# A change to a kernel

A Trainium2 kernel in Tile for eight cores. Each change is traced through the code before it is run; then its result is given, and at the end why.

## The inputs

From the reference program:

~~~python
D_MODEL = 1024
BATCH = 1
SEQ = 256
DEPTH = 1
RET_HEADS = 8
RET_DK = 64
RET_DV = 128
RET_CHUNK = 128
DIFF_HEADS = 8
DIFF_DK = 64
DIFF_DV = 2 * DIFF_DK
Q_BLOCK = 128
EPS = 1e-6
RET_QK = RET_HEADS * RET_DK
RET_V = RET_HEADS * RET_DV
DIFF_QK = DIFF_HEADS * 2 * DIFF_DK
DIFF_V = DIFF_HEADS * DIFF_DV
IN_SPLITS = (RET_QK, RET_QK, RET_V, RET_V, DIFF_QK, DIFF_QK, DIFF_V, DIFF_V, D_MODEL, D_MODEL)
N_IN = 2 * RET_QK + 2 * RET_V + 2 * DIFF_QK + 2 * DIFF_V + 2 * D_MODEL
DEPTH_2 = 2
N_A = DEPTH_2 // 2
N_B = DEPTH_2 - N_A
N_HEADS = 16
HEAD_DIM = D_MODEL // N_HEADS
D_FF = 2816
CONV_WIDTH = 31
RMS_EPS = 1e-6
LN_EPS = 1e-5
HALF_STEP = 0.5
_drawn_inputs = setup_float32
def setup_float32(seed=0):
    out = dict(first_inputs(seed))
    for name, value in second_inputs(seed + 1).items():
        if name != "x":
            out[name + "_2"] = value
    return out
def setup_float32(seed=0):
    import zlib
    import numpy as np
    out = dict(_drawn_inputs(seed))
    spreads = {}
    factors = {'ret_norm_g': 8.0,
     'diff_q_norm_g': 8.0,
     'diff_k_norm_g': 8.0,
     'diff_lq1': 200.0,
     'diff_lk1': 46.352,
     'diff_lq2': 8.0,
     'diff_lk2': 8.0,
     'diff_sub_norm_g': 8.0,
     'ffn1_norm_2': 5.305,
     'mix_norm_2': 4.666,
     'ffn2_norm_2': 6.256,
     'conv_b_pw1_2': 32.222,
     'conv_b_dw_2': 22.959,
     'conv_ln_g_2': 19.764,
     'conv_ln_b_2': 39.9,
     'conv_b_pw2_2': 28.198,
     'kv_norm_2': 18.5,
     'final_norm_2': 25.778}
    for name, (base, spread) in spreads.items():
        noise = np.random.default_rng([zlib.crc32(name.encode()), seed]).standard_normal(out[name].shape)
        drawn = base * np.exp(spread * noise) if base else spread * noise
        out[name] = __import__('jax').numpy.asarray(drawn.astype(out[name].dtype))
    for name, factor in factors.items():
        out[name] = (out[name] * factor).astype(out[name].dtype)
    return out
def setup_inputs():
    return {k: jnp.asarray(v).astype(jnp.bfloat16) for k, v in setup_float32(0).items()}
~~~

## The kernel

This version passes the check below. Parts that the changes do not touch are left out, as marked.

~~~python
import math
import ml_dtypes
import numpy as np
import concourse.bass as bass
from concourse import mybir
ALL = ("core_a", "core_b", "hbm")
BF = mybir.dt.bfloat16
F16 = mybir.dt.float16
F32 = mybir.dt.float32
OP = mybir.AluOpType
AF = mybir.ActivationFunctionType
AX = mybir.AxisListType
# ... lines 13 to 34 left out
def _tables():
# ... lines 36 to 41 left out
    rtab = np.zeros((8, 128, 256), np.float16)
    btab = np.zeros((8, 128, 256), ml_dtypes.bfloat16)
# ... lines 44 to 55 left out
R_DW, R_F1, R_MIX, R_F2, R_KV, R_FIN, R_BP2, R_BDW, R_LNG, R_LNB, R_BA, R_BG = (
    0, 31, 47, 63, 79, 87, 95, 103, 104, 105, 106, 107)
NV = 108
def kernel(tc, ins, outs):
    nc = tc.nc
    out = outs[0]
    V, S, T, G = nc.vector, nc.scalar, nc.tensor, nc.gpsimd
# ... lines 63 to 71 left out
    ):
        def W(shape, dt, name):
            return wp.tile(shape, dt, name=name)
        ov_next = [0, 0]
        def O(shape, dt, name, late=0):
            size = int(np.prod(shape[1:])) * mybir.dt.size(dt)
            off = ov_next[late]
            ov_next[late] = off + (size + 31) // 32 * 32
            return ov.tile(shape, dt, name=name, offset=off)
        def psA(shape, dt=F32):
            return pp.tile(shape, dt, name="psA", tag="A", bufs=3)
        def psB(shape, dt=F32):
            return pp.tile(shape, dt, name="psB", tag="B", bufs=3)
        def psC(shape, dt=F32):
            return pp.tile(shape, dt, name="psC", tag="C", bufs=2)
        pid = nc.sync.partition_id()
# ... lines 88 to 96 left out
        def vrow(tile_, r, n, src, eng=nc.gpsimd, cols=slice(0, 128)):
            eng.dma_start(out=tile_[r:r + n, cols], in_=src)
        for off in (0, 64):
# ... lines 100 to 115 left out
        vrow(vec, R_LNB, 1, ins["conv_ln_b_2"][:, :])
        w_in = ins["w_in"]
        def wcols(tile_ap, src, off, n, mul=128):
            nc.sync.dma_start(
                out=tile_ap,
                in_=src[:, bass.ds(pid * mul + off, n)].rearrange("(k p) c -> p k c", p=128),
            )
        w_qk_r = O([128, 8, 128], BF, "w_qk_r")
        w_qkd = O([128, 8, 256], BF, "w_qkd")
        w_v = O([128, 8, 256], BF, "w_v")
        w_gt = O([128, 8, 256], BF, "w_gt")
        w_mg = O([128, 8, 256], BF, "w_mg")
# ... lines 128 to 133 left out
        rtab = W([128, 256], F16, "rtab")
        btab = W([128, 256], BF, "btab")
        nc.sync.dma_start(out=btab[:], in_=d_btab[bass.ds(pid, 1), :, :].rearrange("a p c -> p (a c)"))
        nc.sync.dma_start(out=rtab[:], in_=d_rtab[bass.ds(pid, 1), :, :].rearrange("a p c -> p (a c)"))
        xo = W([32, 1024], BF, "xo")
        for t in range(2):
            nc.sync.dma_start(out=xo[16 * t:16 * t + 16, :], in_=ins["x"][0, bass.ds(pid * 16 + 128 * t, 16), :])
        wcols(w_gt[:, :, 0:128], w_in[0], 2048, 128)
        wcols(w_gt[:, :, 128:256], w_in[0], 6144, 128)
        wcols(w_mg[:, :, 0:128], w_in[0], 7168, 128)
        wcols(w_mg[:, :, 128:256], w_in[0], 8192, 128)
        w_ro = O([128, 8, 128], BF, "w_ro")
        w_do = O([128, 8, 128], BF, "w_do")
        nc.sync.dma_start(out=w_ro[:], in_=ins["ret_w_o"][0].rearrange("(k p) c -> p k c", p=128))
        nc.sync.dma_start(out=w_do[:], in_=ins["diff_w_o"][0].rearrange("(k p) c -> p k c", p=128))
        w_out = W([128, 1024], BF, "w_out")
        nc.sync.dma_start(out=w_out[:], in_=ins["w_out"][0])
        vrow(vec, R_BA, 1, ins["conv_b_pw1_2"][:, bass.ds(pid * 128, 128)], nc.sync)
        vrow(vec, R_BG, 1, ins["conv_b_pw1_2"][:, bass.ds(pid * 128 + 1024, 128)], nc.sync)
        pending = []
        def later(dst, src):
            pending.append((dst, src))
        def release(after=None):
            if pending:
                dst, src = pending.pop(0)
                ld = nc.sync.dma_start(out=dst, in_=src)
                if after is not None:
                    tc.add_manual_dep(
# ... lines 162 to 170 stand in the diff
            wd = mk([128, 3, 1024], BF, f"wd_{nm}{i}")
# ... lines 172 to 201 stand in the diff
        sel = cst[:, 384:400]
        nc.scalar.preload_act_table_set("natural_log_exp_and_others")
        ident16 = W([128, 128], F16, "ident16")
        rev16 = W([128, 128], F16, "rev16")
        ident32 = W([128, 128], F32, "ident32")
        V.tensor_copy(ident32[:], identb)
        V.tensor_copy(ident16[:], identb)
        V.tensor_copy(rev16[:], rev)
        ones32 = W([128, 128], F32, "ones32")
        onesb = W([128, 128], BF, "onesb")
        zeros = W([128, 256], F32, "zeros")
        V.memset(ones32[:], 1.0)
        V.memset(onesb[:], 1.0)
        V.memset(zeros[:], 0.0)
        gn = W([128, 8], F32, "gn")
        vc0 = W([128, NE], F32, "vc0")
        vc = W([128, NV], F32, "vc")
        def vcol(dst, src, n):
            vps = psC([128, 128], BF)
            T.transpose(vps[:, 0:n], src[0:n, :], identb[0:n, 0:n])
            V.tensor_copy(dst[:], vps[:, 0:n])
        vcol(gn, vecn, 8)
# ... lines 224 to 245 stand in the diff
        lo = O([128, 8, 256], F16, "lo")
        for c4 in range(2):
            xp = psA([128, 4, 256], BF)
            for c in range(4):
                for t in range(2):
                    T.transpose(xp[:, c, 128 * t:128 * t + 128], xt[:, t, 128 * (4 * c4 + c):128 * (4 * c4 + c) + 128], identb)
            for c in range(4):
                k = 4 * c4 + c
                S.activation(hi[:, k, :], xp[:, c, :], AF.Copy, scale=gn[:, k:k + 1])
                V.scalar_tensor_tensor(lo[:, k, :], xp[:, c, :], gn[:, k:k + 1], hi[:, k, :], op0=OP.mult, op1=OP.subtract)
        var1 = W([128, 2], F32, "var1")
        V.tensor_scalar(var1[:], ss[:], 1.0 / 1024, 1e-6, op0=OP.mult, op1=OP.add)
        rtok = W([128, 2], F32, "rtok")
        V.tensor_copy(rtok[:], var1[:])
        rsqrt_(rtok[:], [128, 2], "x")
        epsv = W([128, 2], F32, "epsv")
        V.tensor_scalar(epsv[:], var1[:], 64e-6, None, op0=OP.mult)
        dg = W([128, 2, 128], F32, "dg")
        for t in range(2):
            V.tensor_scalar(dg[:, t, :], identb, rtok[:, t:t + 1], None, op0=OP.mult)
        ssb = psC([128, 256])
        T.matmul(ssb[:], lhsT=ones32[:], rhs=dg[:].rearrange("p t c -> p (t c)"), start=True, stop=True)
        rstd1 = W([128, 256], F32, "rstd1")
        V.tensor_copy(rstd1[:], ssb[:])
        xres = [W([128, 8, 16], F32, f"xres{t}") for t in range(2)]
        xop = psC([128, 8, 32], BF)
        for c in range(8):
            T.transpose(xop[:, c, :], xo[:, 128 * c:128 * c + 128], identb[0:32, 0:32])
        for t in range(2):
            V.tensor_copy(xres[t][:], xop[:, :, 16 * t:16 * t + 16])
# ... lines 276 to 280 left out
        lps = psC([128, 2])
        T.matmul(lps[:], lhsT=ones32[:], rhs=lp[:, 0:2], start=True, stop=True)
        S.activation(lp[:, 2:4], lps[:], AF.Exp)
        lam = W([128, 1], F32, "lam")
        V.scalar_tensor_tensor(lam[:], lp[:, 2:3], 0.2, lp[:, 3:4], op0=OP.add, op1=OP.subtract)
        gcol = W([128, 8], F32, "gcol")
        V.tensor_scalar(gcol[:, 0:1], vc0[:, R_RET:R_RET + 1], math.sqrt(128.0), None, op0=OP.mult)
        V.tensor_scalar(gcol[:, 1:2], vc0[:, R_SUB:R_SUB + 1], 0.8 * math.sqrt(128.0), None, op0=OP.mult)
        V.tensor_scalar(gcol[:, 2:3], vc0[:, R_KG:R_KG + 1], 8.0, None, op0=OP.mult)
        def proj(ps, w, cols, rhs_list):
            n = len(rhs_list) * 8
            i = 0
            for rhs in rhs_list:
                for c in range(8):
                    T.matmul(ps, lhsT=w[:, c, cols], rhs=rhs[:, c, :], start=(i == 0), stop=(i == n - 1))
                    i += 1
        full = slice(0, 128)
        qkh = W([128, 2, 256], F16, "qkh")
        qkl = W([128, 2, 256], F16, "qkl")
        zqk, rq = [], []
        for t in range(2):
            pz = psA([128, 256])
            i = 0
            for src in (hi, lo):
                for c in range(8):
                    T.matmul(pz[:], lhsT=src[:, c, 128 * t:128 * t + 128], rhs=w_qkd[:, c, :], start=(i == 0), stop=(i == 15))
                    i += 1
            sq = sp.tile([128, 4, 64], F32, name="sq")
            S.activation(sq[:].rearrange("p a b -> p (a b)"), pz[:], AF.Square)
            rr = sp.tile([128, 4], F32, name="rr")
            V.tensor_reduce(rr[:], sq[:], axis=AX.X, op=OP.add)
            V.tensor_scalar(rr[:], rr[:], epsv[:, t:t + 1], None, op0=OP.add)
            rsqrt_(rr[:], [128, 4], "q")
            zn = sp.tile([128, 4, 64], F32, name="zn")
            V.tensor_tensor(zn[:], pz[:].rearrange("p (a b) -> p a b", b=64), rr[:].unsqueeze(2).to_broadcast([128, 4, 64]), op=OP.mult)
            pzt = psB([128, 2, 128])
            for j in range(2):
                T.transpose(pzt[:, j, :], zn[:, 2 * j:2 * j + 2, :].rearrange("p a b -> p (a b)"), ident32[:])
            cols = slice(128 * t, 128 * t + 128)
            for j, g_ in enumerate((vc0[:, R_QG:R_QG + 1], gcol[:, 2:3])):
                S.activation(qkh[:, j, cols], pzt[:, j, :], AF.Copy, scale=g_)
                V.scalar_tensor_tensor(qkl[:, j, cols], pzt[:, j, :], g_, qkh[:, j, cols], op0=OP.mult, op1=OP.subtract)
        pr = psA([128, 256])
        proj(pr[:], w_qk_r, full, [hi])
        qr = W([64, 256], F16, "qr")
        kr = W([64, 256], F16, "kr")
        V.tensor_tensor(qr[:], pr[0:64, :], rstd1[0:64, :], op=OP.mult)
        V.tensor_tensor(kr[:], pr[64:128, :], rstd1[64:128, :], op=OP.mult)
        vv = W([128, 2, 256], F16, "vv")
        for t in range(2):
            pv = psA([128, 256])
# ... lines 332 to 337 stand in the diff
            for j in range(2):
                pg = psA([128, 256])
                proj(pg[:], w_, slice(128 * j, 128 * j + 128), [hi])
                gg = sp.tile([128, 256], F32, name="gg")
                V.tensor_tensor(gg[:], pg[:], rstd1[:], op=OP.mult)
                tg = sp.tile([128, 256], F32, name="tg")
                V.tensor_scalar(tg[:], gg[:], -80.0, None, op0=OP.max)
                S.activation(tg[:], tg[:], AF.Exp, scale=-1.0)
                S.activation(tg[:], tg[:], AF.Ln, bias=1.0)
                if dst is sg:
                    S.activation(tg[:], tg[:], AF.Exp, scale=-1.0)
# ... lines 349 to 354 stand in the diff
        for j in range(31):
            G.tensor_scalar(diag[:, j, :], identb, vc[:, R_DW + j:R_DW + j + 1], 0.5, op0=OP.mult, op1=OP.mult)
        shared = []
        def X(shape, dt, name):
            t = W(shape, dt, name)
            shared.append(t)
            return t
        ago = [X([128, 8, 256], F16, f"ago{t}") for t in range(2)]
        NK = 7
        rsb2 = [[[X([128, 512], F16, f"rsb{i}_{t}_{h}") for h in range(2)] for t in range(2)] for i in range(2)]
        agb2 = [[X([128, 8, 128], F16, f"agb{i}_{t}") for t in range(2)] for i in range(2)]
        rst2 = [[X([128, 8, 16], F32, f"rst{i}_{t}") for t in range(2)] for i in range(2)]
        rsb = [rsb2[i % 2] for i in range(NK)]
        agb = [agb2[i % 2] for i in range(NK)]
        rst = [rst2[i % 2] for i in range(NK)]
        agk = [X([128, 8, 128], F16, f"agk{t}") for t in range(2)]
        lnb = [X([128, 8, 2], F32, f"lnb{t}") for t in range(2)]
# ... lines 372 to 398 stand in the diff
                def gained(j, hs):
# ... lines 400 to 497 stand in the diff
                    for c in range(8):
                        T.matmul(py[:, j, :], lhsT=w[:, c, :], rhs=ago[t][:, c, 128 * j:128 * j + 128], start=(c == 0), stop=(c == 7))
                mm = sp.tile([128, 2, 128], F32, name="mm")
# ... lines 501 to 576 stand in the diff
                    for c in range(8):
# ... lines 578 to 606 stand in the diff
                    for b in range(nb):
# ... lines 608 to 648 stand in the diff
                for c in range(8):
                    eng = nc.sync if c % 2 == 0 else nc.scalar
                    eng.dma_start(
# ... lines 652 to 654 stand in the diff
~~~

## The check

Each version is built for the chip and then run in the instruction-level simulator with its race detector on. The run must end, and the outputs must be finite and agree with the reference within bounds. A version can fail by a data race, a semaphore race, a deadlock, NaN or inf, wrong values, a read of memory that it has not written, or a refusal by the build. The simulator fills memory that was never written with NaN and refuses most reads of bytes that still belong to an earlier tile. Tile gives a tile its slot at its first write; tiles of one tag take their slots in the order in which the code first writes them, while other ready work may be reordered; a deadlock over slots is found when the kernel is built.

## Change 1, to the kernel above

~~~diff
--- before.py
+++ after.py
@@ -162,9 +162,9 @@
                         ld.ins,
                         after.ins.name,
                         mybir.DependencyInfo(mybir.DependencyClass.Sync, mybir.DependencyReason.DATA),
-                        reason="load behind an exchange",
+                        reason="load in a gap between exchanges",
                     )
-        def load_ffn(nm, i, n0=0):
+        def load_ffn(nm, i):
             mk = (lambda *a: O(*a, late=1)) if i else W
             wg = mk([128, 8, 352], BF, f"wg_{nm}{i}")
             wu = mk([128, 8, 352], BF, f"wu_{nm}{i}")
@@ -172,30 +172,30 @@
             for w_, src in ((wg, ins[f"{nm}_w_gate_2"]), (wu, ins[f"{nm}_w_up_2"])):
                 for k in range(2):
                     later(w_[:, 4 * k:4 * k + 4, :], src[i, 512 * k:512 * k + 512, :].rearrange("(k p) c -> p k c", p=128))
-            later(wd[:, 0:2, :], ins[f"{nm}_w_down_2"][i, 0:256, :].rearrange("(k p) c -> p k c", p=128))
+            for k in range(2):
+                later(wd[:, k, :], ins[f"{nm}_w_down_2"][i, 128 * k:128 * k + 128, :])
             later(wd[0:96, 2, :], ins[f"{nm}_w_down_2"][i, 256:352, :])
-            for _ in range(n0):
-                release()
             return wg, wu, wd
+        def latercols(dst, src, off, n):
+            for k in range(2):
+                rows = slice(512 * k, 512 * k + 512)
+                sl_ = src[rows, :] if off is None else src[rows, bass.ds(pid * n + off, n)]
+                later(dst[:, 4 * k:4 * k + 4, :], sl_.rearrange("(k p) c -> p k c", p=128))
         wf = {}
-        wf["ffn1", 0] = load_ffn("ffn1", 0, 4)
-        def latercols(dst, src, off, n):
-            later(dst, src[:, bass.ds(pid * n + off, n)].rearrange("(k p) c -> p k c", p=128))
+        wf["ffn1", 0] = load_ffn("ffn1", 0)
         w_pa = W([128, 8, 128], BF, "w_pa")
         w_pg = W([128, 8, 128], BF, "w_pg")
-        latercols(w_pa[:], ins["conv_w_pw1_2"][0], 0, 128)
-        latercols(w_pg[:], ins["conv_w_pw1_2"][0], 1024, 128)
+        latercols(w_pa, ins["conv_w_pw1_2"][0], 0, 128)
+        latercols(w_pg, ins["conv_w_pw1_2"][0], 1024, 128)
         w_p2 = W([128, 1024], BF, "w_p2")
         later(w_p2[:], ins["conv_w_pw2_2"][0])
+        while pending:
+            release()
         wf["ffn2", 0] = load_ffn("ffn2", 0)
         w_k = W([128, 8, 128], BF, "w_k")
         w_vv = W([128, 8, 128], BF, "w_vv")
-        latercols(w_k[:], ins["w_kv_2"], 0, 128)
-        latercols(w_vv[:], ins["w_kv_2"], 1024, 128)
         w_q = W([128, 8, 128], BF, "w_q")
-        later(w_q[:], ins["attn_w_q_2"][0].rearrange("(k p) c -> p k c", p=128))
         w_ao = W([128, 1024], BF, "w_ao")
-        later(w_ao[:], ins["attn_w_o_2"][0])
         identb = cst[:, 0:128]
         rev = cst[:, 128:256]
         maskr = cst[:, 256:384]
@@ -224,22 +224,30 @@
         def col(r, n=1):
             return vc[:, r:r + n]
         I32 = mybir.dt.int32
-        def rsqrt_(v, shape, tag):
+        def rsqrt_steps(v, shape, tag):
             y = sp.tile(shape, F32, name="rsy" + tag)
             h = sp.tile(shape, F32, name="rsh" + tag)
             a = sp.tile(shape, F32, name="rsa" + tag)
             V.tensor_scalar(a[:].bitcast(I32), v.bitcast(I32), 1, None, op0=OP.logical_shift_right)
+            V.tensor_scalar(h[:], v, -0.5, None, op0=OP.mult)
+            yield
             V.tensor_scalar(y[:].bitcast(I32), a[:].bitcast(I32), -1.0, float(0x5F3759DF), op0=OP.mult, op1=OP.add)
-            V.tensor_scalar(h[:], v, -0.5, None, op0=OP.mult)
+            yield
             for it in range(2):
                 if shape[1] == 1:
                     V.scalar_tensor_tensor(a[:], y[:], h[:], y[:], op0=OP.mult, op1=OP.mult)
                 else:
                     V.tensor_tensor(a[:], y[:], y[:], op=OP.mult)
+                    yield
                     V.tensor_tensor(a[:], a[:], h[:], op=OP.mult)
+                yield
                 V.scalar_tensor_tensor(y[:] if it == 0 else v, a[:], 1.5, y[:], op0=OP.add, op1=OP.mult)
+                yield
+        def rsqrt_(v, shape, tag):
+            for _ in rsqrt_steps(v, shape, tag):
+                pass
         ss = W([128, 2], F32, "ss")
-        junk = W([128, 1024], BF, "junk")
+        junk = O([128, 1024], BF, "junk")
         for t in range(2):
             V.scalar_tensor_tensor(junk[:], xt[:, t, :], 1.0, xt[:, t, :], op0=OP.mult, op1=OP.mult, accum_out=ss[:, t:t + 1])
         hi = O([128, 8, 256], F16, "hi")
@@ -332,6 +340,39 @@
             for c in range(8):
                 T.matmul(pv[:], lhsT=hi[:, c, 128 * t:128 * t + 128], rhs=w_v[:, c, :], start=(c == 0), stop=(c == 7))
             S.activation(vv[:, t, :], pv[:], AF.Copy, scale=rtok[:, t:t + 1])
+        def scores1(t):
+            kw = 128 * (t + 1)
+            q0 = 128 * t
+            pe = sp.tile([128, 2, 256], F16, name="pe")
+            sums = sp.tile([128, 2], F32, name="sums")
+            nm = sp.tile([128, 2], F32, name="nm")
+            for j in range(2):
+                rows = slice(64 * j, 64 * j + 64)
+                s_ = psB([128, 256])
+                T.matmul(s_[:, 0:kw], lhsT=identb, rhs=btab[:, 256 - kw:256], start=True, stop=False)
+                for n_, (a_, b_) in enumerate(((qkh, qkh), (qkl, qkh), (qkh, qkl))):
+                    T.matmul(s_[:, 0:kw], lhsT=a_[rows, 0, q0:q0 + 128], rhs=b_[rows, 1, 0:kw], start=False, stop=(n_ == 2))
+                V.tensor_reduce(nm[:, j:j + 1], s_[:, 0:kw], axis=AX.X, op=OP.max, negate=True)
+                S.activation(pe[:, j, 0:kw], s_[:, 0:kw], AF.Exp, bias=nm[:, j:j + 1], accum_out=sums[:, j:j + 1])
+            rc = sp.tile([128, 2], F32, name="rc")
+            V.reciprocal(rc[:], sums[:])
+            V.tensor_tensor(rc[:, 1:2], rc[:, 1:2], lam[:], op=OP.mult)
+            t2 = sp.tile([128, 256], F32, name="t2")
+            V.tensor_scalar(t2[:, 0:kw], pe[:, 1, 0:kw], rc[:, 1:2], None, op0=OP.mult)
+            aa = sp.tile([128, 256], F16, name="aa")
+            V.scalar_tensor_tensor(aa[:, 0:kw], pe[:, 0, 0:kw], rc[:, 0:1], t2[:, 0:kw], op0=OP.mult, op1=OP.subtract)
+            aT = sp.tile([128, 2, 128], F16, name="aT")
+            pt = psC([128, 2, 128], F16)
+            for b in range(t + 1):
+                T.transpose(pt[:, b, :], aa[:, 128 * b:128 * b + 128], ident16[:])
+            V.tensor_copy(aT[:, 0:t + 1, :], pt[:, 0:t + 1, :])
+            sc = sp.tile([128, 2, 128], F16, name="sc")
+            psc = psB([128, 2, 128])
+            for b in range(t + 1):
+                T.matmul(psc[:, b, :], lhsT=kr[:, 128 * b:128 * b + 128], rhs=qr[:, q0:q0 + 128], start=True, stop=True)
+            V.tensor_tensor(sc[:, 0:t + 1, :], psc[:, 0:t + 1, :], rtab[:, 256 - kw:256].rearrange("p (b n) -> p b n", n=128), op=OP.mult)
+            return aT, sc
+        sat = [scores1(t) for t in range(2)]
         sg = W([128, 2, 256], F32, "sg")
         mgs = W([128, 2, 256], F32, "mgs")
         for w_, dst in ((w_gt, sg), (w_mg, mgs)):
@@ -349,6 +390,28 @@
                     V.tensor_tensor(sg[:, j, :], tg[:], gg[:], op=OP.mult)
                 else:
                     S.activation(mgs[:, j, :], tg[:], AF.Exp, scale=-1.0)
+        last_exp = []
+        def values1(t, aT, sc):
+            q0 = 128 * t
+            po = psA([128, 2, 128])
+            for b in range(t + 1):
+                T.matmul(po[:, 0, :], lhsT=vv[:, b, 0:128], rhs=sc[:, b, :], start=(b == 0), stop=(b == t))
+            for b in range(t + 1):
+                T.matmul(po[:, 1, :], lhsT=vv[:, b, 128:256], rhs=aT[:, b, :], start=(b == 0), stop=(b == t))
+            o2 = sp.tile([128, 2, 128], BF, name="o2")
+            S.activation(o2[:], po[:], AF.Square)
+            pn = psC([128, 2, 128])
+            T.matmul(pn[:].rearrange("p a b -> p (a b)"), lhsT=onesb[:], rhs=o2[:].rearrange("p a b -> p (a b)"), start=True, stop=True)
+            rn = sp.tile([128, 2, 128], F32, name="rn")
+            V.tensor_scalar(rn[:], pn[:], 128e-6, None, op0=OP.add)
+            S.activation(rn[:], rn[:], AF.Ln)
+            last_exp.append(S.activation(rn[:], rn[:], AF.Exp, scale=-0.5))
+            V.tensor_tensor(rn[:], rn[:], sg[:, :, q0:q0 + 128], op=OP.mult)
+            o16 = sp.tile([128, 2, 128], F16, name="o16")
+            for j in range(2):
+                V.scalar_tensor_tensor(o16[:, j, :], po[:, j, :], gcol[:, j:j + 1], rn[:, j, :], op0=OP.mult, op1=OP.mult)
+            return o16
+        o16s = [values1(t, *sat[t]) for t in range(2)]
         vcol(vc, vec, NV)
         V.tensor_scalar(gcol[:, 3:4], col(R_BG), 0.5, None, op0=OP.mult)
         diag = W([128, 31, 128], BF, "diag")
@@ -372,27 +435,22 @@
         nsem = 2 + 4 * 2 * NK + 2 + 2
         with tc.collective(replica_groups=GROUPS, shared_outs=[s[:] for s in shared], sems=nsem) as cc:
             sem_i = [0]
-            def xchg(dst, src, loads=1, **pat):
+            def xchg(dst, src, **pat):
                 s = cc.sems[sem_i[0]]
                 sem_i[0] += 1
                 inc = cc.remote_dma_broadcast_einops(dst[:], src, remote_sem=s, **pat)
-                trig = cc.last_trigger
                 cc.wait_inc(s, inc, acquire=[dst[:]])
-                for _ in range(loads):
-                    release(trig)
-            def reduce_stage(i, t, lhs_list, scale, gains, bias=False):
-                n = len(lhs_list)
-                pds = [psB([128, 512]) for _ in range(2)]
-                for j, (lh, rw) in enumerate(lhs_list):
-                    for hh in range(2):
-                        T.matmul(pds[hh][:], lhsT=lh, rhs=rw[:, 512 * hh:512 * hh + 512], start=(j == 0), stop=(j == n - 1))
-                for hh in range(2):
-                    part = sp.tile([128, 512], F16, name=f"part{hh}")
-                    S.activation(part[:, 0:256], pds[hh][:, 0:256], AF.Copy)
-                    V.tensor_copy(part[:, 256:512], pds[hh][:, 256:512])
-                    xchg(rsb[i][t][hh], part[:], loads=hh, rearrange="R (S p) f -> S (R p) f")
-                if bias:
-                    V.tensor_tensor(xres[t][:], xres[t][:], col(R_BP2, 8).unsqueeze(2).to_broadcast([128, 8, 16]), op=OP.add)
+            for t in range(2):
+                xchg(ago[t], o16s[t][:].rearrange("p a b -> p (a b)"), repeat="R p f -> S p R f")
+            ld = nc.scalar.preload_act_table_set("silu_and_others")
+            for e_ in last_exp:
+                tc.add_manual_dep(
+                    ld.ins,
+                    e_.ins.name,
+                    mybir.DependencyInfo(mybir.DependencyClass.Sync, mybir.DependencyReason.DATA),
+                    reason="table set after the last exp",
+                )
+            def reduce_steps(i, t, scale, gains, bias=False):
                 sm = psC([128, 9, 16])
                 s2 = sp.tile([128, 8, 16], BF, name="s2")
                 xgs = [sp.tile([128, 8, 16], F16, name=f"xg{j}") for j in range(len(gains))]
@@ -400,98 +458,94 @@
                     gr = gains[j][0]
                     n_ = hs.stop - hs.start
                     V.tensor_tensor(xgs[j][:, hs, :], xres[t][:, hs, :], vc[:, gr + hs.start:gr + hs.stop].unsqueeze(2).to_broadcast([128, n_, 16]), op=OP.mult)
+                if bias:
+                    V.tensor_tensor(xres[t][:], xres[t][:], col(R_BP2, 8).unsqueeze(2).to_broadcast([128, 8, 16]), op=OP.add)
                 for hh in range(2):
                     hs = slice(4 * hh, 4 * hh + 4)
                     rb = rsb[i][t][hh]
                     for c in range(4):
                         T.matmul(sm[:, 4 * hh + c, :], lhsT=rb[:, 128 * c:128 * c + 128], rhs=sel, start=True, stop=True)
-                    V.scalar_tensor_tensor(xres[t][:, hs, :], sm[:, hs, :], scale, xres[t][:, hs, :], op0=OP.mult, op1=OP.add)
+                    r_ = V.scalar_tensor_tensor(xres[t][:, hs, :], sm[:, hs, :], scale, xres[t][:, hs, :], op0=OP.mult, op1=OP.add)
+                    if hh == 0:
+                        release(r_)
                     gained(0, hs)
                     S.activation(s2[:, hs, :], xres[t][:, hs, :], AF.Square)
+                    if hh == 0:
+                        yield
                 xchg(gains[0][1], xgs[0][:].rearrange("p a b -> p (a b)"), repeat="R p f -> S p R f")
+                yield
                 for c in range(8):
                     T.matmul(sm[:, 8, :], lhsT=onesb[:], rhs=s2[:, c, :], start=(c == 0), stop=(c == 7))
+                yield
                 rv = sp.tile([128, 16], F32, name="rv")
                 V.tensor_scalar(rv[:], sm[:, 8, :], 1.0 / 1024, 1e-6, op0=OP.mult, op1=OP.add)
-                rsqrt_(rv[:], [128, 16], "k")
+                yield
+                yield from rsqrt_steps(rv[:], [128, 16], "k")
                 xchg(rst[i][t], rv[:], repeat="R p f -> S p R f")
                 for j in range(1, len(gains)):
                     gained(j, slice(0, 8))
                     xchg(gains[j][1], xgs[j][:].rearrange("p a b -> p (a b)"), repeat="R p f -> S p R f")
+                yield
+            def down_steps(i, t, lhs_list):
+                n = len(lhs_list)
+                pds = [psB([128, 512]) for _ in range(2)]
+                for j, (lh, rw) in enumerate(lhs_list):
+                    for hh in range(2):
+                        mm_ = T.matmul(pds[hh][:], lhsT=lh, rhs=rw[:, 512 * hh:512 * hh + 512], start=(j == 0), stop=(j == n - 1))
+                yield
+                for hh in range(2):
+                    part = sp.tile([128, 512], F16, name=f"part{hh}")
+                    S.activation(part[:, 0:288], pds[hh][:, 0:288], AF.Copy)
+                    V.tensor_copy(part[:, 288:512], pds[hh][:, 288:512])
+                    xchg(rsb[i][t][hh], part[:], rearrange="R (S p) f -> S (R p) f")
+                    if hh == 0:
+                        release(mm_)
+                    yield
             def chunk(ag, c):
                 return ag[:, :, 16 * c:16 * c + 16]
             def rstd(i, t):
                 return rst[i][t][:].rearrange("p a b -> p (a b)")
             def rstd2(i, t, p=128):
                 return rst[i][t][0:p].rearrange("p a b -> p (a b)").unsqueeze(1).to_broadcast([p, 2, 128])
-            def ffn(nm, li, i, t, ag, gains):
+            def ffn_steps(nm, li, i, t, ag):
                 wg, wu, wd = wf[nm, li]
                 hid = sp.tile([128, 3, 128], F16, name="hid")
-                lhs = []
-                for m in range(3):
-                    mw = 128 if m < 2 else 96
-                    pg = psA([128, 2, 128])
+                pgs, gus = {}, {}
+                mws = (128, 128, 96)
+                def mm(m):
+                    mw = mws[m]
+                    pg = pgs[m] = psA([128, 2, 128])
                     for j, w in enumerate((wg, wu)):
                         for c in range(8):
                             T.matmul(pg[0:mw, j, :], lhsT=w[:, c, 128 * m:128 * m + mw], rhs=chunk(ag, c), start=(c == 0), stop=(c == 7))
-                    gu = sp.tile([128, 2, 128], F32, name="gu")
-                    V.tensor_tensor(gu[0:mw], pg[0:mw], rstd2(i - 1, t, mw), op=OP.mult)
-                    sl = sp.tile([128, 128], F32, name="sl")
+                def act(m):
+                    mw = mws[m]
+                    gu = gus[m] = sp.tile([128, 2, 128], F32, name="gu")
+                    V.tensor_tensor(gu[0:mw], pgs[m][0:mw], rstd2(i - 1, t, mw), op=OP.mult)
+                    sl = gus[m, "s"] = sp.tile([128, 128], F32, name="sl")
                     S.activation(sl[0:mw, :], gu[0:mw, 0, :], AF.Silu)
-                    V.tensor_tensor(hid[0:mw, m, :], sl[0:mw, :], gu[0:mw, 1, :], op=OP.mult)
-                    lhs.append((hid[0:mw, m, :], wd[0:mw, m, :]))
-                reduce_stage(i, t, lhs, 0.5, gains)
-            last_exp = []
-            def block1(t):
-                kw = 128 * (t + 1)
-                q0 = 128 * t
-                pe = sp.tile([128, 2, 256], F16, name="pe")
-                sums = sp.tile([128, 2], F32, name="sums")
-                nm = sp.tile([128, 2], F32, name="nm")
-                for j in range(2):
-                    rows = slice(64 * j, 64 * j + 64)
-                    s_ = psB([128, 256])
-                    T.matmul(s_[:, 0:kw], lhsT=identb, rhs=btab[:, 256 - kw:256], start=True, stop=False)
-                    for n_, (a_, b_) in enumerate(((qkh, qkh), (qkl, qkh), (qkh, qkl))):
-                        T.matmul(s_[:, 0:kw], lhsT=a_[rows, 0, q0:q0 + 128], rhs=b_[rows, 1, 0:kw], start=False, stop=(n_ == 2))
-                    V.tensor_reduce(nm[:, j:j + 1], s_[:, 0:kw], axis=AX.X, op=OP.max, negate=True)
-                    S.activation(pe[:, j, 0:kw], s_[:, 0:kw], AF.Exp, bias=nm[:, j:j + 1], accum_out=sums[:, j:j + 1])
-                rc = sp.tile([128, 2], F32, name="rc")
-                V.reciprocal(rc[:], sums[:])
-                V.tensor_tensor(rc[:, 1:2], rc[:, 1:2], lam[:], op=OP.mult)
-                t2 = sp.tile([128, 256], F32, name="t2")
-                V.tensor_scalar(t2[:, 0:kw], pe[:, 1, 0:kw], rc[:, 1:2], None, op0=OP.mult)
-                aa = sp.tile([128, 256], F16, name="aa")
-                V.scalar_tensor_tensor(aa[:, 0:kw], pe[:, 0, 0:kw], rc[:, 0:1], t2[:, 0:kw], op0=OP.mult, op1=OP.subtract)
-                aT = sp.tile([128, 2, 128], F16, name="aT")
-                pt = psC([128, 2, 128], F16)
-                for b in range(t + 1):
-                    T.transpose(pt[:, b, :], aa[:, 128 * b:128 * b + 128], ident16[:])
-                V.tensor_copy(aT[:, 0:t + 1, :], pt[:, 0:t + 1, :])
-                sc = sp.tile([128, 2, 128], F16, name="sc")
-                psc = psB([128, 2, 128])
-                for b in range(t + 1):
-                    T.matmul(psc[:, b, :], lhsT=kr[:, 128 * b:128 * b + 128], rhs=qr[:, q0:q0 + 128], start=True, stop=True)
-                V.tensor_tensor(sc[:, 0:t + 1, :], psc[:, 0:t + 1, :], rtab[:, 256 - kw:256].rearrange("p (b n) -> p b n", n=128), op=OP.mult)
-                po = psA([128, 2, 128])
-                for b in range(t + 1):
-                    T.matmul(po[:, 0, :], lhsT=vv[:, b, 0:128], rhs=sc[:, b, :], start=(b == 0), stop=(b == t))
-                for b in range(t + 1):
-                    T.matmul(po[:, 1, :], lhsT=vv[:, b, 128:256], rhs=aT[:, b, :], start=(b == 0), stop=(b == t))
-                o2 = sp.tile([128, 2, 128], BF, name="o2")
-                S.activation(o2[:], po[:], AF.Square)
-                pn = psC([128, 2, 128])
-                T.matmul(pn[:].rearrange("p a b -> p (a b)"), lhsT=onesb[:], rhs=o2[:].rearrange("p a b -> p (a b)"), start=True, stop=True)
-                rn = sp.tile([128, 2, 128], F32, name="rn")
-                V.tensor_scalar(rn[:], pn[:], 128e-6, None, op0=OP.add)
-                S.activation(rn[:], rn[:], AF.Ln)
-                last_exp.append(S.activation(rn[:], rn[:], AF.Exp, scale=-0.5))
-                V.tensor_tensor(rn[:], rn[:], sg[:, :, q0:q0 + 128], op=OP.mult)
-                o16 = sp.tile([128, 2, 128], F16, name="o16")
-                for j in range(2):
-                    V.scalar_tensor_tensor(o16[:, j, :], po[:, j, :], gcol[:, j:j + 1], rn[:, j, :], op0=OP.mult, op1=OP.mult)
-                xchg(ago[t], o16[:].rearrange("p a b -> p (a b)"), repeat="R p f -> S p R f")
-            def block1b(t):
+                def hidden(m):
+                    mw = mws[m]
+                    V.tensor_tensor(hid[0:mw, m, :], gus[m, "s"][0:mw, :], gus[m][0:mw, 1, :], op=OP.mult)
+                mm(0)
+                mm(1)
+                yield
+                act(0)
+                act(1)
+                yield
+                hidden(0)
+                yield
+                mm(2)
+                yield
+                hidden(1)
+                yield
+                act(2)
+                yield
+                hidden(2)
+                yield
+                yield from down_steps(i, t, [(hid[0:mws[m], m, :], wd[0:mws[m], m, :]) for m in range(3)])
+            FFN_MERGE = (0, 0, 2, 1, 1, 3, 1, 1, 1, 2)
+            def block1b_steps(t):
                 q0 = 128 * t
                 py = psA([128, 2, 128])
                 for j, w in enumerate((w_ro, w_do)):
@@ -501,76 +555,73 @@
                 V.tensor_tensor(mm[:], py[:], mgs[:, :, q0:q0 + 128], op=OP.mult)
                 m16 = sp.tile([128, 128], F16, name="m16")
                 V.tensor_tensor(m16[:], mm[:, 0, :], mm[:, 1, :], op=OP.add)
-                reduce_stage(0, t, [(m16[:], w_out)], 1.0, [(R_F1, agb[0][t])])
-            for t in range(2):
-                block1(t)
-            ld = nc.scalar.preload_act_table_set("silu_and_others")
-            for e_ in last_exp:
-                tc.add_manual_dep(
-                    ld.ins,
-                    e_.ins.name,
-                    mybir.DependencyInfo(mybir.DependencyClass.Sync, mybir.DependencyReason.DATA),
-                    reason="table set after the last exp",
-                )
-            for t in range(2):
-                block1b(t)
-            wf["ffn1", 1] = load_ffn("ffn1", 1)
-            wf["ffn2", 1] = load_ffn("ffn2", 1)
-            for t in range(2):
-                ffn("ffn1", 0, 1, t, agb[0][t], [(R_MIX, agb[1][t])])
+                yield
+                yield from down_steps(0, t, [(m16[:], w_out)])
             glu = W([128, 286], F16, "glu")
             V.memset(glu[:, 0:30], 0.0)
-            def conv(t):
+            cvs = {}
+            def conv1_steps(t):
                 ag = agb[1][t]
                 pg = psA([128, 2, 128])
-                for j, w in enumerate((w_pa, w_pg)):
+                for j, w in enumerate((w_pg, w_pa)):
                     for c in range(8):
                         T.matmul(pg[:, j, :], lhsT=w[:, c, :], rhs=chunk(ag, c), start=(c == 0), stop=(c == 7))
+                yield
                 gb = sp.tile([128, 2, 128], F32, name="gu")
                 V.tensor_tensor(gb[:], pg[:], rstd2(1, t), op=OP.mult)
                 th = sp.tile([128, 128], F32, name="th")
-                S.activation(th[:], gb[:, 1, :], AF.Tanh, bias=gcol[:, 3:4], scale=0.5)
+                S.activation(th[:], gb[:, 0, :], AF.Tanh, bias=gcol[:, 3:4], scale=0.5)
                 ab = sp.tile([128, 128], F32, name="ab")
-                V.tensor_scalar(ab[:], gb[:, 0, :], col(R_BA), None, op0=OP.add)
+                V.tensor_scalar(ab[:], gb[:, 1, :], col(R_BA), None, op0=OP.add)
                 V.scalar_tensor_tensor(glu[:, 30 + 128 * t:158 + 128 * t], th[:], 1.0, ab[:], op0=OP.add, op1=OP.mult)
+                yield
                 pc = psA([128, 128])
                 for j in range(31):
-                    T.matmul(pc[:], lhsT=diag[:, j, :], rhs=glu[:, 128 * t + j:128 * t + j + 128], start=(j == 0), stop=(j == 30))
-                cs = sp.tile([128, 2, 128], F32, name="cs")
+                    mm_ = T.matmul(pc[:], lhsT=diag[:, j, :], rhs=glu[:, 128 * t + j:128 * t + j + 128], start=(j == 0), stop=(j == 30))
+                    if j == 8:
+                        yield
+                release(mm_)
+                yield
+                cs = cvs[t] = sp.tile([128, 2, 128], F32, name="cs")
                 V.tensor_scalar(cs[:, 0, :], pc[:], col(R_BDW), None, op0=OP.add)
-                S.activation(cs[:, 1, :], cs[:, 0, :], AF.Square)
+                S.activation(cs[:, 1, :], pc[:], AF.Square, bias=col(R_BDW))
                 pst = psC([128, 2])
                 for j in range(2):
                     T.matmul(pst[:, j:j + 1], lhsT=cs[:, j, :], rhs=ones32[:, 0:1], start=True, stop=True)
                 row = sp.tile([128, 2], F32, name="row")
                 V.tensor_copy(row[:], pst[:])
                 xchg(lnb[t], row[:], repeat="R p f -> S p R f")
+                yield
+            CONV1_MERGE = (0, 2, 1, 4, 5)
+            def conv2_steps(t):
+                cs = cvs[t]
                 ms = sp.tile([128, 2], F32, name="ms")
                 V.tensor_reduce(ms[:], lnb[t][:].rearrange("p r j -> p j r"), axis=AX.X, op=OP.add)
                 V.tensor_scalar(ms[:], ms[:], 1.0 / 1024, None, op0=OP.mult)
                 ab2 = sp.tile([128, 2], F32, name="ab2")
                 V.tensor_tensor(ab2[:, 1:2], ms[:, 0:1], ms[:, 0:1], op=OP.mult)
                 V.scalar_tensor_tensor(ab2[:, 0:1], ms[:, 1:2], 1e-5, ab2[:, 1:2], op0=OP.add, op1=OP.subtract)
-                rsqrt_(ab2[:, 0:1], [128, 1], "l")
+                yield
+                for _ in rsqrt_steps(ab2[:, 0:1], [128, 1], "l"):
+                    pass
+                dl = sp.tile([128, 2, 128], F32, name="dl")
+                pb = psC([128, 2, 128])
                 V.scalar_tensor_tensor(ab2[:, 1:2], ms[:, 0:1], -1.0, ab2[:, 0:1], op0=OP.mult, op1=OP.mult)
-                dl = sp.tile([128, 2, 128], F32, name="dl")
                 for j in range(2):
-                    V.tensor_scalar(dl[:, j, :], identb, ab2[:, j:j + 1], None, op0=OP.mult)
-                pb = psC([128, 2, 128])
-                T.matmul(pb[:].rearrange("p a b -> p (a b)"), lhsT=ones32[:], rhs=dl[:].rearrange("p a b -> p (a b)"), start=True, stop=True)
+                    V.tensor_scalar(dl[:, j, :], ident32[:], ab2[:, j:j + 1], None, op0=OP.mult)
+                yield
+                for j in range(2):
+                    T.matmul(pb[:, j, :], lhsT=ones32[:], rhs=dl[:, j, :], start=True, stop=True)
                 dd = sp.tile([128, 128], F32, name="dd")
                 V.tensor_tensor(dd[:], pb[:, 0, :], cs[:, 0, :], op=OP.mult)
                 V.tensor_tensor(dd[:], pb[:, 1, :], dd[:], op=OP.add)
                 ac = sp.tile([128, 128], F16, name="ac")
                 S.activation(ac[:], dd[:], AF.Silu, bias=col(R_LNB), scale=col(R_LNG))
-                reduce_stage(2, t, [(ac[:], w_p2)], 1.0, [(R_F2, agb[2][t])], bias=True)
-            for t in range(2):
-                conv(t)
-            for t in range(2):
-                ffn("ffn2", 0, 3, t, agb[2][t], [(R_F1 + 8, agb[3][t]), (R_KV, agk[t])])
+                yield
+                yield from down_steps(2, t, [(ac[:], w_p2)])
             krev = W([128, 2, 128], F16, "krev")
             vrev = W([128, 2, 128], F16, "vrev")
-            def kvproj(t):
+            def kv_steps(t):
                 ag = agk[t]
                 pk = psA([128, 2, 128])
                 for j, w in enumerate((w_k, w_vv)):
@@ -578,29 +629,34 @@
                         T.matmul(pk[:, j, :], lhsT=w[:, c, :], rhs=chunk(ag, c), start=(c == 0), stop=(c == 7))
                 kv = sp.tile([128, 2, 128], F16, name="kv")
                 V.tensor_tensor(kv[:], pk[:], rstd2(3, t), op=OP.mult)
-                pt = psC([128, 2, 128], F16)
+                yield
+                pt = psA([128, 2, 128], F16)
                 for j in range(2):
                     T.transpose(pt[:, j, :], kv[:, j, :], ident16[:])
                 kvt = sp.tile([128, 2, 128], F16, name="kvt")
                 V.tensor_copy(kvt[:], pt[:])
-                pr = psC([128, 2, 128])
+                yield
+                pr = psA([128, 2, 128])
                 T.matmul(pr[:, 0, :], lhsT=kvt[:, 0, :], rhs=rev16[:], start=True, stop=True)
                 T.matmul(pr[:, 1, :], lhsT=rev16[:], rhs=kvt[:, 1, :], start=True, stop=True)
                 S.activation(krev[:, t, :], pr[:, 0, :], AF.Copy)
                 S.activation(vrev[:, t, :], pr[:, 1, :], AF.Copy)
-            for t in range(2):
-                ffn("ffn1", 1, 4, t, agb[3][t], [(R_MIX + 8, agb[4][t])])
-                kvproj(t)
-            def attn(t):
+                yield
+            def attn_steps(t):
                 nb = t + 1
+                nk = 128 * nb
                 ag = agb[4][t]
                 pq_ = psA([128, 128])
                 for c in range(8):
                     T.matmul(pq_[:], lhsT=w_q[:, c, :], rhs=chunk(ag, c), start=(c == 0), stop=(c == 7))
+                yield
                 q16 = sp.tile([128, 128], F16, name="q16")
                 V.scalar_tensor_tensor(q16[:], pq_[:], 0.125, rstd(4, t), op0=OP.mult, op1=OP.mult)
-                nk = 128 * nb
                 zs = [psB([128, nk]) for _ in range(2)]
+                th = sp.tile([128, 2, 256], F32, name="zth")
+                cp = sp.tile([128, 2, 257], F32, name="zcp")
+                wt = sp.tile([128, 2, 256], F16, name="zwt")
+                V.memset(cp[:, :, 0:1], 1.0)
                 for h in range(2):
                     rows = slice(64 * h, 64 * h + 64)
                     z = zs[h]
@@ -608,41 +664,37 @@
                         T.matmul(z[:, 128 * b:128 * b + 128], lhsT=q16[rows, :], rhs=krev[rows, t - b, :], start=True, stop=(b > 0))
                         if b == 0:
                             T.matmul(z[:, 0:128], lhsT=identb, rhs=maskr, start=False, stop=True)
-                th = sp.tile([128, 2, 256], F32, name="zth")
-                cp = sp.tile([128, 2, 257], F32, name="zcp")
-                wt = sp.tile([128, 2, 256], F16, name="zwt")
-                V.memset(cp[:, :, 0:1], 1.0)
+                    S.activation(th[:, h, 0:nk], z[:], AF.Tanh, scale=0.5)
+                yield
                 pw = psA([128, 2, 2, 128], F16)
                 wT = sp.tile([128, 2, 2, 128], F16, name="zwT")
                 for h in range(2):
-                    S.activation(th[:, h, 0:nk], zs[h][:], AF.Tanh, scale=0.5)
                     V.tensor_scalar(th[:, h, 0:nk], th[:, h, 0:nk], -0.5, 0.5, op0=OP.mult, op1=OP.add)
                     V.tensor_tensor_scan(cp[:, h, 1:nk + 1], th[:, h, 0:nk], zeros[:, 0:nk], 1.0, op0=OP.mult, op1=OP.add)
+                    yield
                     V.tensor_tensor(wt[:, h, 0:nk], cp[:, h, 0:nk], cp[:, h, 1:nk + 1], op=OP.subtract)
                     for b in range(nb):
                         T.transpose(pw[:, h, b, :], wt[:, h, 128 * b:128 * b + 128], ident16[:])
                     S.activation(wT[:, h, 0:nb, :], pw[:, h, 0:nb, :], AF.Copy)
-                po = psC([128, 128])
+                    yield
+                po = psB([128, 128])
                 for h in range(2):
                     rows = slice(64 * h, 64 * h + 64)
                     for b in range(nb):
                         T.matmul(po[rows, :], lhsT=vrev[:, t - b, rows], rhs=wT[:, h, b, :], start=(b == 0), stop=(b == t))
                 ao = sp.tile([128, 128], F16, name="ao")
                 V.tensor_copy(ao[:], po[:])
-                reduce_stage(5, t, [(ao[:], w_ao)], 1.0, [(R_F2 + 8, agb[5][t])])
-            for t in range(2):
-                attn(t)
-            for t in range(2):
-                ffn("ffn2", 1, 6, t, agb[5][t], [(R_FIN, agb[6][t])])
-            for t in range(2):
+                yield
+                yield from down_steps(5, t, [(ao[:], w_ao)])
+            def final(t):
+                ot = sp.tile([128, 8, 128], BF, name="ot")
+                pt = psA([128, 8, 128], F16)
+                for r in range(8):
+                    T.transpose(pt[:, r, :], agb[6][t][:, r, :], ident16[:])
                 rt = sp.tile([128, 8, 16], F32, name="rt")
                 V.tensor_tensor(rt[:], rst[6][t][:], sel.unsqueeze(1).to_broadcast([128, 8, 16]), op=OP.mult)
                 rf = sp.tile([128, 8], F32, name="rf")
                 V.tensor_reduce(rf[:], rt[:], axis=AX.X, op=OP.add)
-                ot = sp.tile([128, 8, 128], BF, name="ot")
-                pt = psA([128, 8, 128], F16)
-                for r in range(8):
-                    T.transpose(pt[:, r, :], agb[6][t][:, r, :], ident16[:])
                 for r in range(3):
                     S.activation(ot[:, r, :], pt[:, r, :], AF.Copy, scale=rf[:, r:r + 1])
                 V.tensor_tensor(ot[:, 3:8, :], pt[:, 3:8, :], rf[:, 3:8].unsqueeze(2).to_broadcast([128, 5, 128]), op=OP.mult)
@@ -652,3 +704,57 @@
                         out=out[0, 128 * t:128 * t + 128, 128 * c:128 * c + 128].rearrange("(r s) p -> s r p", s=16),
                         in_=ot[16 * c:16 * c + 16, :, :],
                     )
+            def steps(g, n=1000):
+                for _ in range(n):
+                    if g is None or next(g, "end") == "end":
+                        return
+            def merge(f, r, pattern):
+                for n_ in pattern:
+                    steps(f, 1)
+                    steps(r, n_)
+                steps(f)
+                steps(r)
+            def chain(*gs):
+                for g in gs:
+                    yield from g
+            stage = {
+                0: (1.0, lambda t: [(R_F1, agb[0][t])]),
+                1: (0.5, lambda t: [(R_MIX, agb[1][t])]),
+                2: (1.0, lambda t: [(R_F2, agb[2][t])]),
+                3: (0.5, lambda t: [(R_F1 + 8, agb[3][t]), (R_KV, agk[t])]),
+                4: (0.5, lambda t: [(R_MIX + 8, agb[4][t])]),
+                5: (1.0, lambda t: [(R_F2 + 8, agb[5][t])]),
+                6: (0.5, lambda t: [(R_FIN, agb[6][t])]),
+            }
+            def red(i, t):
+                sc_, g_ = stage[i]
+                return reduce_steps(i, t, sc_, g_(t), bias=(i == 2))
+            ENG = {mybir.EngineType.PE, mybir.EngineType.DVE, mybir.EngineType.Activation, mybir.EngineType.Pool, mybir.EngineType.SP}
+            with tc.manual_schedule(engines=ENG):
+                steps(block1b_steps(0))
+                wf["ffn1", 1] = load_ffn("ffn1", 1)
+                merge(block1b_steps(1), red(0, 0), (0, 0, 2, 3))
+                latercols(w_k, ins["w_kv_2"], 0, 128)
+                latercols(w_vv, ins["w_kv_2"], 1024, 128)
+                latercols(w_q, ins["attn_w_q_2"][0], None, 128)
+                later(w_ao[:], ins["attn_w_o_2"][0])
+                wf["ffn2", 1] = load_ffn("ffn2", 1)
+                merge(ffn_steps("ffn1", 0, 1, 0, agb[0][0]), red(0, 1), FFN_MERGE)
+                merge(ffn_steps("ffn1", 0, 1, 1, agb[0][1]), red(1, 0), FFN_MERGE)
+                merge(conv1_steps(0), red(1, 1), CONV1_MERGE)
+                merge(conv1_steps(1), conv2_steps(0), (0, 0, 0, 3, 3))
+                merge(conv2_steps(1), red(2, 0), (2, 3, 4, 1, 1, 1))
+                merge(ffn_steps("ffn2", 0, 3, 0, agb[2][0]), red(2, 1), FFN_MERGE)
+                merge(ffn_steps("ffn2", 0, 3, 1, agb[2][1]), red(3, 0), FFN_MERGE)
+                merge(ffn_steps("ffn1", 1, 4, 0, agb[3][0]), red(3, 1), FFN_MERGE)
+                merge(ffn_steps("ffn1", 1, 4, 1, agb[3][1]), red(4, 0), FFN_MERGE)
+                steps(kv_steps(0))
+                merge(attn_steps(0), chain(kv_steps(1), red(4, 1)), (1, 2, 3, 3, 2, 2, 1, 1, 1))
+                merge(attn_steps(1), red(5, 0), (0, 2, 2, 3, 2, 2, 1))
+                merge(ffn_steps("ffn2", 1, 6, 0, agb[5][0]), red(5, 1), FFN_MERGE)
+                merge(ffn_steps("ffn2", 1, 6, 1, agb[5][1]), red(6, 0), FFN_MERGE)
+                final(0)
+                steps(red(6, 1))
+                final(1)
+                while pending:
+                    release()
~~~

### Trace

1. Hunks in order.
 - `load_ffn` loses `n0`; `wd` rows 0:256 become two queued loads. `latercols` queues two loads per tile. `while pending: release()` drains the queue before `wf["ffn2", 0]`. The queueing of w_k, w_vv, w_q and w_ao moves down.
 - `rsqrt_steps` becomes a generator; `junk` moves from `W` to `O`.
 - `block1` splits into `scores1` and `values1`, outside the collective; psA, psB and psC tags.
 - `xchg` no longer calls `release`; the `ago` exchanges are issued first.
 - `reduce_stage` splits into `reduce_steps` and `down_steps`, each with one `release`.
 - ffn, conv, kv, attn and final become generators or functions; kv moves its PSUM tiles to psA, and attn `po` to psB.
 - `manual_schedule` holds the merges and a last `while pending: release()`.

2. Drain of the first queue. Is everything used early loaded early? `ffn1,0` queues 4 + 3 loads, w_pa and w_pg 2 each, w_p2 one. `while pending: release()` pops all of them, so ffn1, conv1 and conv2 weights are written ahead of their readers. The queue then holds only `ffn2,0`.

3. `rsqrt_steps`. `a` = v >> 1, `h` = -0.5v, then y = -a + magic, then two Newton rounds; the last writes `v`. Moving `h` ahead of `y` changes no value, and `rsqrt_` runs the generator to its end. Closed.

4. `junk` in `O`. It is a 2048-byte output of the VectorE square-sum, with its own offset from `ov_next[0]`. No other live early tile gets that offset. The late tiles begin at offset 0 of the same pool: wg 5632, wu 5632, wd 6144 bytes, so 17408 per ffn and 34816 for the two of layer 1. The printed early tiles are 2048 + 4 × 4096 + 2 × 2048 + 2048 + 2 × 4096 = 32768 bytes. The late region therefore lies over bytes that early tiles wrote.

5. Early block. Is `vv`, `sg` or `gcol` written before `values1`? `vv` comes from the loop above `scores1`, `sg` from the loop between, and gcol columns 0 to 2 earlier. `lam` precedes `scores1`. aT and sc of t = 0 and t = 1 are live together; the depth of `sp` stands in left-out lines, so that count cannot be formed.

6. Semaphores. Two for `ago`, four per (i, t) for 14 pairs = 56, two for `lnb`, two for `agk`: 62. `nsem` = 2 + 56 + 2 + 2 = 62. All cores run one program order, so each index means the same exchange everywhere.

7. Reused exchange buffers. Can rst[5][0] land on rst[3][0] while a peer still reads it in `kv_steps(0)`? The sender needs every core's stage 5 part, and a core sends that after `attn_steps(0)`, which reads krev made by `kv_steps(0)`. The data order closes it. rsb[i+2] over rsb[i] closes alike: stage i+1 waits on agb[i] from the reader.

8. PSUM tags. `down_steps` takes two of three psB slots; attn takes two for `zs`, one for `po`, then two once `zs` is read. `sm` holds one of two psC slots through a reduction; conv2 `pb` takes the other. In attn(0), `pw` holds one psA slot while kv(1) cycles through the others. No circular hold appears in the printed order.

9. Does each load under `manual_schedule` come before its reader in program order? The only pops now are one in `reduce_steps` (hh == 0), one in `down_steps` (hh == 0, after the matmuls), one in `conv1_steps`, and the end loop. The queue, numbered:
 - 1 to 7: ffn2,0.
 - 8 to 14: ffn1,1.
 - 15 to 18: w_k, w_vv; 19, 20: w_q; 21: w_ao.
 - 22, 23: wg of ffn2,1; 24, 25: its wu; 26, 27: `wd[:, 0]`, `wd[:, 1]`; 28: `wd[0:96, 2]`.

10. Running total of pops at the end of each schedule line:
 - block1b(0): 1. block1b(1) with red(0,0): 3.
 - ffn1,0 t0 with red(0,1): 5; t1 with red(1,0): 7.
 - conv1(0) with red(1,1): 9. conv1(1) with conv2(0): 11. conv2(1) with red(2,0): 13.
 - ffn2,0 t0 with red(2,1): 15; it needs 1 to 7, all there. t1 with red(3,0): 17.
 - ffn1,1 t0 with red(3,1): 19; it needs 8 to 14, there. t1 with red(4,0): 21.
 - kv(0) needs 15 to 18, there. attn(0) with red(4,1): 23; it needs 19 to 21, there.
 - attn(1) with red(5,0): 25.
 The queue is never empty at a pop, so no pop is lost.

11. `merge(ffn_steps("ffn2", 1, 6, 0, ...), red(5, 1), FFN_MERGE)` begins at 25. `mm(0)` and `mm(1)` read wg and wu, items 22 to 25: written. After the third f step the pattern gives two red steps; the first pops 26, `wd[:, 0, :]`. The second has no release. The f steps then go mm(2), hidden(1), act(2), hidden(2), and the eighth enters `down_steps`, whose matmuls use `rhs=rw[:, 512 * hh:...]` with rw = `wd[0:128, 1, :]` and `wd[0:96, 2, :]`. Items 27 and 28 are still in `pending`.

12. Does anything write them earlier? Item 27 is popped by `release(mm_)` after these matmuls, and 28 by red(6,0) in the next merge. Cross-check: before the matmuls there are 12 reductions' pops, 12 downs' and 2 convs', 26 in all; 28 are needed. A load issued later in the program is a later writer, so dependency tracking orders it after the read. The bytes of `wd[:, 1]` lie at 17408 + 11264 + 2048 = 30720 to 32768 of the overlay: in the new tile never written, and previously held by an early tile.

13. Weighing. The step 7 reuse is ordered, and step 5's pool depth cannot be settled. Step 11 is certain on every schedule: TensorE is expected to read two thirds of `wd` of ffn2, layer 1, for t = 0 before their loads exist. The forecast is a read of memory never written or still holding another tile's data, ahead of any NaN in the output.

Verdict before the run: it reads memory that it has not written, or goes out of bounds (chance of passing: 4 in 100).

### Result

The version read memory that it had not written, or went out of bounds.

~~~text
concourse.bass_interp.WorkerFailure: Worker process crashed during simulation: 1 (exit code 1), 2 (exit code 1), 3 (exit code 1), 4 (exit code 1), 5 (exit code 1), 6 (exit code 1), 7 (exit code 1), 8 (exit code 1)
Worker 1 raised RuntimeError: Attempt to read data for sbuf tensor wd_ffn21_786 (id: 155) accessed memory that's potentially conflicting with
- hi_215 (line 80, id: 46)
(The other workers' errors are in this exception's `raised`, and on stderr.)
~~~

## Trying a fix

Step 11 found it: `wd_ffn21` is that step's `wd`, whose items 27 and 28 are unqueued too late, and `hi_215` is the early tile still owning the bytes. Two more pops are needed before t = 0's `down_steps`; draining before that merge leaves earlier gaps unchanged.

~~~diff
--- before.py
+++ after.py
@@ -752,4 +752,6 @@
                 merge(attn_steps(0), chain(kv_steps(1), red(4, 1)), (1, 2, 3, 3, 2, 2, 1, 1, 1))
                 merge(attn_steps(1), red(5, 0), (0, 2, 2, 3, 2, 2, 1))
+                while pending:
+                    release()
                 merge(ffn_steps("ffn2", 1, 6, 0, agb[5][0]), red(5, 1), FFN_MERGE)
                 merge(ffn_steps("ffn2", 1, 6, 1, agb[5][1]), red(6, 0), FFN_MERGE)
@@ -757,4 +759,2 @@
                 steps(red(6, 1))
                 final(1)
-                while pending:
-                    release()
~~~

At 25 pops the moved loop issues items 26 to 28, so every `wd` write precedes its matmuls in the program. Later `release` calls find an empty list and do nothing. The three loads wait for the last uses of early tiles, all long past, so no circular wait is expected. The remaining risk is a fault that the crash hid in stage 6 or `final`: a race on a reused exchange buffer, or wrong values. Chance of passing: 84 in 100.

The patched version passed the check.

The run bears out steps 9 to 12: with the three pending loads issued before the `ffn2,1` merge, the check passes; the patched version was not run on a chip. It cures the fault, since each `wd` load now precedes its reader. It gives up the spread of items 26 to 28 over gaps: they go out together with no `after`. By the count, a second `release` in `reduce_steps` could serve instead; that was not run.

## Why change 1 failed

The code decides it: a load queued by `later` exists only once `release` pops it, and Tile makes a read wait only for writes that come before it in the program. Before the change each `xchg` called `release` once, except the first of the two `rsb` exchanges of a stage (`loads=hh`): 42 calls by this point, against the 27 loads left after the four that `load_ffn` popped at once. In the failing program a chip would multiply t = 0 by stale bytes (not run).

The trace in hindsight. The forecast before the change's run was right; steps 9 to 12 decided it.

Step 8 is false in "`pw` holds one psA slot while kv(1) cycles through the others": with the pattern `(1, 2, 3, ...)` all three steps of kv(1) are taken before the third attn step creates `pw`. It did not affect the outcome.

Step 5 left the depth of `sp` open because of left-out lines; the result settles that the build accepted it, and the patched version leaves those blocks alone. Step 12's "previously held by an early tile" is confirmed by the message. The printed `O` calls alone end that tile at byte 28672, below `wd[:, 1]`, so an early tile in left-out lines likely shifts it.

To carry over. When weight loads are popped from a queue one at a time at fixed points, count the pops that come before each reader in issue order against that load's position in the queue. Do so most carefully for the last tile queued, when a change splits loads or moves the pops.
